# A change to a kernel

A Trainium2 kernel in Tile. Each change is traced through the code before it is run; then its result is given, and at the end why.

## The inputs

From the reference program:

~~~python
D_MODEL = 1024
BATCH = 1
SEQ = 1024
DEPTH = 1
GDN_HEAD_K = 128
GDN_HEAD_V = 128
GDN_HEADS = D_MODEL // GDN_HEAD_V
GDN_CONV = 4
GDN_CHUNK = 64
GDN_QK_DIM = GDN_HEADS * GDN_HEAD_K
GDN_V_DIM = GDN_HEADS * GDN_HEAD_V
GDN_CONV_DIM = 2 * GDN_QK_DIM + GDN_V_DIM
ATT_HEAD_DIM = 128
ATT_HEADS = D_MODEL // ATT_HEAD_DIM
ATT_KV_HEADS = 2
ATT_Q_DIM = ATT_HEADS * ATT_HEAD_DIM
ATT_KV_DIM = ATT_KV_HEADS * ATT_HEAD_DIM
IDX_HEADS = 8
IDX_DIM = 64
TOPK_MAX = 256
Q_BLOCK = 128
ROPE_THETA = 500000.0
ROPE_FRACTION = 4
D_FF = 4 * D_MODEL
EPS = 1e-6
IN_SPLITS = (GDN_CONV_DIM, GDN_V_DIM, GDN_HEADS, GDN_HEADS,
             ATT_Q_DIM, ATT_KV_DIM, ATT_KV_DIM,
             IDX_HEADS * IDX_DIM, IDX_DIM, IDX_HEADS,
             D_MODEL, D_MODEL)
IN_PROJ_DIM = (GDN_CONV_DIM + GDN_V_DIM + 2 * GDN_HEADS + ATT_Q_DIM + 2 * ATT_KV_DIM
               + IDX_HEADS * IDX_DIM + IDX_DIM + IDX_HEADS + 2 * D_MODEL)
kernel_name = "hybrid_gdn_dsa_gated_merge"
def setup_inputs(seed: int = 0) -> dict:
    key = jax.random.key(seed)
    ks = jax.random.split(key, 14)
    f32 = jnp.float32
    def gain(k, n):
        return 1.0 + 0.02 * jax.random.normal(k, (DEPTH, n), f32)
    x = jax.random.normal(ks[0], (BATCH, SEQ, D_MODEL), f32)
    norm_mix_g = gain(ks[1], D_MODEL)
    w_in = jax.random.normal(ks[2], (DEPTH, D_MODEL, IN_PROJ_DIM), f32) * D_MODEL ** -0.5
    conv_w = jax.random.normal(ks[3], (DEPTH, GDN_CONV, GDN_CONV_DIM), f32) * GDN_CONV ** -0.5
    a_log = jnp.log(jax.random.uniform(ks[4], (DEPTH, GDN_HEADS), f32, 1.0, 16.0))
    dt = jnp.exp(jax.random.uniform(ks[5], (DEPTH, GDN_HEADS), f32, math.log(1e-3), math.log(1e-1)))
    dt_bias = dt + jnp.log(-jnp.expm1(-dt))
    gdn_norm_g = gain(ks[6], GDN_HEAD_V)
    q_norm_g = gain(ks[7], ATT_HEAD_DIM)
    k_norm_g = gain(ks[8], ATT_HEAD_DIM)
    w_out = jax.random.normal(ks[9], (DEPTH, D_MODEL, D_MODEL), f32) * D_MODEL ** -0.5
    norm_mlp_g = gain(ks[10], D_MODEL)
    w_mlp_up = jax.random.normal(ks[11], (DEPTH, D_MODEL, D_FF), f32) * D_MODEL ** -0.5
    w_mlp_down = jax.random.normal(ks[12], (DEPTH, D_FF, D_MODEL), f32) * D_FF ** -0.5
    return {"x": x, "norm_mix_g": norm_mix_g, "w_in": w_in, "conv_w": conv_w,
            "a_log": a_log, "dt_bias": dt_bias, "gdn_norm_g": gdn_norm_g,
            "q_norm_g": q_norm_g, "k_norm_g": k_norm_g, "w_out": w_out,
            "norm_mlp_g": norm_mlp_g, "w_mlp_up": w_mlp_up, "w_mlp_down": w_mlp_down}
def setup_inputs(seed=0):
    import zlib
    import numpy as np
    out = dict(_drawn_inputs(seed))
    spreads = {}
    factors = {'norm_mix_g': 3.883,
     'gdn_norm_g': 8.0,
     'q_norm_g': 8.0,
     'k_norm_g': 8.0,
     'norm_mlp_g': 11.997}
    for name, (base, spread) in spreads.items():
        noise = np.random.default_rng([zlib.crc32(name.encode()), seed]).standard_normal(out[name].shape)
        drawn = base * np.exp(spread * noise) if base else spread * noise
        out[name] = __import__('jax').numpy.asarray(drawn.astype(out[name].dtype))
    for name, factor in factors.items():
        out[name] = (out[name] * factor).astype(out[name].dtype)
    return out
~~~

## The kernel

This version passes the check below. Parts that the changes do not touch are left out, as marked.

~~~python
import math
from contextlib import ExitStack
import numpy as np
import concourse.bass as bass
import concourse.tile as tile
from concourse import mybir
F32 = mybir.dt.float32
F32R = mybir.dt.float32r
BF16 = mybir.dt.bfloat16
F16 = mybir.dt.float16
I32 = mybir.dt.int32
AF = mybir.ActivationFunctionType
OP = mybir.AluOpType
AX = mybir.AxisListType
PSUM = bass.MemoryType.PSUM
DRAM = bass.MemoryType.DRAM
P = 128
S = 1024
D = 1024
NB = S // P
KT = D // P
HALF = 512
H = 8
FF = 4096
EPS = 1e-6
TOPK = 256
EARLY = 3
NEG = -1.0e30
LOW = -1.0e38
BIG = 3.0e38
C_GK = 1024
C_GV = 2048
C_GZ = 3072
C_GA = 4096
C_GB = 4104
C_AQ = 4112
C_AK = 5136
C_AV = 5392
C_IQ = 5648
C_IK = 6160
C_IW = 6224
C_GATEA = 6232
C_GATEB = 7256
def body(tc, a, out, dbg=None):
    nc = tc.nc
    ctx = ExitStack()
    V, A, G, PE, SY = nc.vector, nc.scalar, nc.gpsimd, nc.tensor, nc.sync
    def pool(name, bufs=1, side=None, space=None):
        kw = {}
        if space is not None:
            kw["space"] = space
        elif side is not None:
            kw["side"] = side
        if space is not DRAM:
            kw["reuse_waits"] = "tile"
        es = ExitStack()
        p = es.enter_context(tc.tile_pool(name=name, bufs=bufs, **kw))
        return p, es
    def dump(name, ap):
        if dbg and name in dbg:
            SY.dma_start(dbg[name], ap)
# ... lines 62 to 68 left out
    G.memset(padl.tile([P, 32], F32, name="padl"), 0.0)
# ... lines 70 to 79 left out
    def slot(i, shape, dt):
        return w8.tile(shape, dt, name=f"w{i}")
    wv = Weave(tc)
    V_, A_, G_, PE_, SY_ = (wv.engine(e, n) for e, n in ((V, "V"), (A, "A"), (G, "G"), (PE, "PE"), (SY, "SY")))
    def rsq_w(pl, dst, src, n, tag):
        t = pl.tile([P, n], F32, name=tag + "t")
        V_.tensor_scalar(dst.bitcast(I32), src.bitcast(I32), -0.5, float(0x5F3759DF), op0=OP.mult, op1=OP.add)
        for _ in range(3):
            yield
            V_.scalar_tensor_tensor(t, dst, -0.5, src, op0=OP.mult, op1=OP.mult)
            yield
            V_.tensor_tensor(t, t, dst, op=OP.mult)
            yield
            V_.scalar_tensor_tensor(dst, t, 1.5, dst, op0=OP.add, op1=OP.mult)
# ... lines 94 to 99 left out
    NV = 96 + 8 + 8 + 1
    ident = cst.tile([P, P], F32, name="ident")
    vecs = cst.tile([P, NV], F32, name="vecs")
    g025 = cst.tile([P, 1], F32, name="g025")
    dtb = cst.tile([P, H], F32, name="dtb")
    alg = cst.tile([P, H], F32, name="alg")
    nss, nms, nr = (cst.tile([P, NB], F32, name=n) for n in ("nss", "nms", "nr"))
    halves = lambda t: [t[:, h, :] for h in range(2)]
    def hpair(nm, dt=F32R):
        return htp.tile([P, 2, HALF], dt, name=nm)
# ... lines 110 to 113 left out
    triu = ix.tile([P, P], F32, name="triu")
    ropeA = ix.tile([P, 2, NB, 32], F32, name="ropeA")
    ropeI = ix.tile([P, 2, NB, 16], F32, name="ropeI")
    ones = ix.tile([P, P], F32, name="ones")
    identr = ix.tile([P, P], F32R, name="identr")
    qng = ix.tile([P, P], F32, name="qng")
    kng = ix.tile([P, P], F32, name="kng")
    QD = dr.tile([S, H * P], F32, name="QD")
    KD = dr.tile([S, 2 * P], F32, name="KD")
    GC = dr.tile([H, S], F32, name="GC")
    XD = dr.tile([S, D], F32, name="XD")
    VD = dr.tile([S, 2 * P], F32, name="VD")
    xs, vrow = [], scp.tile([P, P], F32, name="tkcm")
    def load(u):
        if u == 0:
            raws[u] = ix.tile([P, KT, P], F32, name="iq", bufs=2)
            G_.memset(raws[u][:, :, 88:], 0.0)
        else:
            raws[u] = ix.tile([P, KT, 256], F32, name="wraw")
        for dst, src, n in units[u][1]:
            SY_.dma_start(raws[u][:, :, dst:dst + n], w_in[:, src:src + n].rearrange("(k p) c -> p k c", p=P))
    def loads():
        G_.memset(ones, 1.0)
        for half in range(2):
            if half == 0:
                ts = [ix.tile([P, NB, 256], F32, name="pj", bufs=2).rearrange("p a b -> p (a b)") for _ in range(2)]
                xs.extend(t[:, o:o + D] for t in ts for o in (0, D))
            else:
                xs.extend([slot(1, [P, D], F32), slot(5, [P, D], F32)]
                          + [ix.tile([P, D], F32, name="irl", bufs=2) for _ in range(2)])
# ... lines 144 to 164 left out
    def after(key):
        wv.add(0, later(wv.busy["SY"] + SY_LATENCY, key))
    def later(t, key):
        yield t - wv.now
        wv.done(*key)
    def warm():
        yield 1.0
        ps = pd.tile([P, 4, P], F32, name="dd")
        for i in range(96):
            if ("norm", 0) in wv.ev:
                break
            PE_.matmul(ps[:, i % 4, :], ones, ones, start=True, stop=True)
            yield 0.0
    def vectors():
        yield ("vrow",)
        pv = p1.tile([P, 4, P], F32, name="tp")
        PE_.transpose(pv[:, 0, :NV], vrow[:NV, :], ident[:NV, :NV])
        yield ("norm", 0)
        V_.tensor_copy(vecs, pv[:, 0, :NV])
        yield
        V_.tensor_scalar(g025, vecs[:, 112:113], 0.25, None, op0=OP.mult)
        wv.done("vecs")
    def norm1(half):
        bs = slice(half * 4, half * 4 + 4)
        for tb in range(4 * half, 4 * half + 4):
# ... lines 190 to 193 left out
            junk = scp.tile([P, S], BF16, name="tkeq")
# ... lines 195 to 215 left out
        for k in range(0, KT, 2):
            if k > 2 or half:
                yield ("ht", half - (k < 4), (k - 3) % KT)
            ps = ps_.tile([P, 2, HALF], F32, name="sq")
# ... lines 220 to 223 left out
    def ht_out(half, k, ps):
        g = vecs[:, 96 + k:97 + k]
        yield 0.2
        A_.activation(ht_hi[k][half], ps, AF.Copy, scale=g)
        yield
        V_.scalar_tensor_tensor(ht_lo[k][half], ps, g, ht_hi[k][half].bitcast(F32), op0=OP.mult, op1=OP.subtract)
        yield
        wv.done("ht", half, k)
# ... lines 232 to 258 left out
    def dense():
        jobs = [(0, 0), (1, 0), (0, 1), (1, 1), (1, 2)]
        jobs += [(u, t) for u in range(2, len(units)) for t in range(3 if u == 2 else 4)]
        for u, t2 in jobs:
# ... lines 263 to 265 left out
            if u == 0:
                if t2 == 0:
                    outs[u] = ix.tile([P, S], F32, name="misc")
                    wv.add(1, misc_post())
                ps = pd.tile([P, HALF], F32, name="dd")
# ... lines 271 to 282 left out
            if t2 == 0:
                if nm[0] == "i":
                    outs[u] = ix.tile([P, 6, 256], F32, name="iq", bufs=2)
                    wv.add(1, iq_post(u - 1, outs[u]))
                else:
                    if u > 4:
                        yield {5: ("score", 0), 6: ("stored", 3), 7: ("stored", 4), 8: ("score", 1)}[u]
                    outs[u] = ix.tile([P, NB, 256], F32, name="iq" if u in (5, 8) else "pj", bufs=2)
                    wv.add(3, proj_post(u, nm, outs[u]))
            ps = pd.tile([P, 2, 256], F32, name="dd")
# ... lines 293 to 307 left out
    def drain(dst, ps, key):
        yield 0.2
        A_.activation(dst, ps, AF.Copy)
        yield
        wv.done(*key)
    def rope(pl, v, tab, nb, b0, heads, hd, tag, eng):
        w = 2 * hd
        sw = pl.tile([P, nb, heads, w], F32, name=tag + "s")
        c_ = tab[:, 0, b0:b0 + nb, :]
        s_ = tab[:, 1, b0:b0 + nb, :]
        for hh in range(heads):
            yield
            eng.tensor_tensor(sw[:, :, hh, 0:hd], v[:, :, hh, hd:w], s_[:, :, 0:hd], op=OP.mult)
            eng.tensor_tensor(sw[:, :, hh, hd:w], v[:, :, hh, 0:hd], s_[:, :, hd:w], op=OP.mult)
            eng.tensor_tensor(v[:, :, hh, 0:w], v[:, :, hh, 0:w], c_, op=OP.mult)
            eng.tensor_tensor(v[:, :, hh, 0:w], v[:, :, hh, 0:w], sw[:, :, hh, :], op=OP.add)
    def col(name, pl=cst):
        return pl.tile([P, NB, H], F32, name=name)
    c64 = lambda t: t.rearrange("p b h -> p (b h)")
    gx, gt, gu, gl_, gd = (col(n, ix) for n in ("gx", "gt", "gu", "gl_", "gd"))
    aexp = cst.tile([P, H], F32, name="aexp")
    beta = col("beta")
    gc, ngc, eg, egl, egd = (col(n) for n in ("gc", "ngc", "eg", "egl", "egd"))
    iw = ix.tile([P, NB, H], F32, name="iw")
    mt = ix.tile([P, NB, P], F32, name="mt")
    kT = []
    def misc_post():
        misc = outs[0]
        for half in range(2):
            yield ("half", half)
            ps = p1.tile([P, 4, P], F32, name="tp")
# ... lines 339 to 348 left out
        khh = ix.tile([P, NB, P], F32R, name="irl", bufs=2)
        kll = ix.tile([P, NB, P], F32R, name="misc")
# ... lines 351 to 356 left out
        for nm, src in (("ikh", khh), ("ikl", kll)):
            t = ix.tile([P, S], F32R, name=nm)
            for half in range(2):
                ps = p1.tile([P, 4, P], F32, name="tp")
# ... lines 361 to 372 left out
        A_.activation(gt, gt, AF.Exp, scale=-1.0)
# ... lines 374 to 394 left out
        pg = p1.tile([P, 4, P], F32, name="tp")
        PE_.matmul(pg[:, 0, :64], triu, c64(gl_), start=True, stop=True)
        PE_.matmul(pg[:, 1, :64], ones, c64(gl_), start=True, stop=True)
        yield
        V_.tensor_copy(c64(gc), pg[:, 0, :64])
# ... lines 400 to 407 left out
        pg = p1.tile([P, 4, P], F32, name="tp")
        PE_.transpose(pg[:64, 0, :], c64(gx), ident)
        yield
        gr = ix.tile([64, P], F32, name="gt")
# ... lines 412 to 414 left out
    scores = {qb: mkp.tile([P, (qb + 1) * P], F32, name=f"sc{qb}") for qb in range(2, NB)}
    def iq_post(u, out):
# ... lines 417 to 423 left out
        def flush(n):
            while len(pend) > n:
                qb, hd, rl, n_ = pend.pop(0)
                sc = iw[:, qb, hd:hd + 1]
                if hd == 0:
                    V_.tensor_scalar(scores[qb], rl[:, :n_], sc, None, op0=OP.mult)
                else:
                    V_.scalar_tensor_tensor(scores[qb], rl[:, :n_], sc, scores[qb], op0=OP.mult, op1=OP.add)
                if hd == 7:
                    G_.affine_select(scores[qb][:, n_ - P:], scores[qb][:, n_ - P:], pattern=[[-1, P]],
                                     compare_op=OP.is_ge, fill=LOW, base=0, channel_multiplier=1)
                    wv.done("scores", qb)
        for qb in range(2, NB):
            n = (qb + 1) * P
            if qb % 2 == 0:
                yield
                qs = ix.tile([P, 2, 4, P], F32R, name="iqs", bufs=1)
                s_ = slice(qb - 2, qb)
                A_.activation(qs[:, :, :, 0:64], q[:, s_], AF.Copy)
                yield
                V_.tensor_tensor(qs[:, :, :, 64:128], q[:, s_], qs[:, :, :, 0:64].bitcast(F32), op=OP.subtract)
                yield
            ps = p1.tile([P, 4, P], F32, name="tp")
            for i in range(4):
                PE_.matmul(ps[:, i, :], qs[:, qb % 2, i, :], identr, start=True, stop=True)
            yield
            flush(1)
            qt = ix.tile([P, 4, P], F32R, name="iqt", bufs=2)
            A_.activation(qt, ps, AF.Copy)
            yield
            for i in range(4):
                pq = ps_.tile([P, S], F32, name="sq")
                for c0 in range(0, n, HALF):
                    c1 = min(n, c0 + HALF)
                    PE_.matmul(pq[:, c0:c1], qt[:, i, :], kT[0][:, c0:c1], start=True, stop=False)
                    PE_.matmul(pq[:, c0:c1], qt[:, i, :], kT[1][:, c0:c1], start=False, stop=True)
                yield
                flush(1)
                rl = ix.tile([P, S], F32, name="irl", bufs=2)
# ... lines 463 to 468 left out
    def proj_post(u, nm, t):
# ... lines 470 to 474 left out
        if nm != "av":
# ... lines 476 to 478 left out
            ss = ix.tile([P, NB, 2], F32, name="hss", bufs=2)
            for b in range(NB):
                yield "A"
                for hh in range(2):
                    junk = ix.tile([P, P], BF16, name="hj")
# ... lines 484 to 488 left out
            r = ix.tile([P, NB, 2], F32, name="hr", bufs=2)
# ... lines 490 to 500 left out
    MK = dr.tile([NB, P, S], BF16, name="MK")
    masks = {qb: scores[qb].bitcast(BF16)[:, :(qb + 1) * P] for qb in range(2, NB)}
    thr = scp.tile([P, 6], F32, name="thr")
    cand = scp.tile([P, 6], F32, name="cand")
    cnt = scp.tile([P, 6], F32, name="cnt")
    tmp = scp.tile([P, 6], I32, name="tki")
    def search(cs, act):
# ... lines 508 to 510 left out
        for bit in range(31, -1, -1):
# ... lines 512 to 515 left out
            if act is None:
                for qb in range(2, 6):
                    yield "V"
                    junk = scp.tile([P, S], F16, name="tkeq")
# ... lines 520 to 522 left out
            else:
                yield "A"
                n = (act + 1) * P
                junk = scp.tile([P, S], F16, name="tkcm")
                A_.activation(junk[:, :n], scores[act], AF.Sign, scale=-1.0, bias=cand[:, cs],
                              accum_out=cnt[:, cs])
                lim, cmp = float(n - 2 * TOPK), OP.is_le
# ... lines 530 to 541 left out
        nxt = scp.tile([P, 2], F32, name="nxt", bufs=2)
# ... lines 543 to 545 left out
        junk = scp.tile([P, S], F16, name="tkeq")
        V_.tensor_scalar(junk[:, :n], scores[act], thr[:, cs], None, op0=OP.is_gt, op1=OP.add, accum_out=cnt[:, cs])
        for p_, c0 in enumerate((0, HALF)):
            yield "V"
            c1 = min(n, c0 + HALF)
            big = scp.tile([P, HALF], F32, name="tkcm")
            V_.tensor_scalar(big[:, :c1 - c0], scores[act][:, c0:c1], thr[:, cs], BIG, op0=OP.is_le, op1=OP.mult)
            V_.tensor_tensor_reduce(out=big[:, :c1 - c0], in0=scores[act][:, c0:c1], in1=big[:, :c1 - c0],
                                    op0=OP.add, op1=OP.min, scale=1.0, scalar=BIG, accum_out=nxt[:, p_:p_ + 1])
        yield
        V_.tensor_tensor(nxt[:, 0:1], nxt[:, 0:1], nxt[:, 1:2], op=OP.min)
# ... lines 557 to 566 left out
    def select():
# ... lines 568 to 570 left out
        need = scp.tile([P, 6], F32, name="need")
        for qb in range(2, NB):
            yield "V"
            junk = scp.tile([P, S], F16, name="tkeq")
# ... lines 575 to 578 left out
        for qb in range(2, NB):
            n = (qb + 1) * P
            th = thr[:, qb - 2:qb - 1]
            eq = scp.tile([P, S], F16, name="tkeq")
            cum = scp.tile([P, S], F16, name="tkcm")
# ... lines 584 to 596 left out
        for qb in range(2):
            m = scp.tile([P, 2, P], BF16, name="tkcm")
# ... lines 599 to 610 left out
    wv.add(9, dense())
    for c in ((slice(0, 4), None), (slice(4, 5), 6), (slice(5, 6), 7)):
        wv.add(8, search(*c))
    wv.add(8, select())
    M1 = [dr.tile([4, P, S], F32, name=f"M1_{g}") for g in range(2)]
    SG = [dr.tile([4, P, S], F32, name=f"SG_{g}") for g in range(2)]
    ZA = [dr.tile([NB, 4, 32, 32], F32, name=f"ZA{h}") for h in range(H)]
    ZU = [dr.tile([NB * 4, 8, 4, 32], F32, name=f"ZU{h}") for h in range(H)]
    blk = lambda t, b: t[:, b * P:(b + 1) * P]
    st = [dict() for _ in range(H)]
    gunits = [(0, "k"), (0, "q"), (0, "v"), (1, "k")]
# ... lines 622 to 630 left out
    def wtile(kind, u):
        i = {"r": (2, 2), "h": (6, 0), "l": (7, 4)}[kind][u % 2]
        return slot(i, [P, KT, P], F32 if kind == "r" else F32R)
    def gload(u):
        h, c = gunits[u]
        c0 = cstart[c] + h * P
        graws[u] = wtile("r", u)
        SY_.dma_start(graws[u], w_in[:, c0:c0 + P].rearrange("(k p) c -> p k c", p=P))
# ... lines 639 to 658 left out
    def gdense():
        yield ("pdense", len(units) - 1)
        for u in range(len(gunits)):
# ... lines 662 to 665 left out
            for half in range(2):
                if u:
                    yield ("drained", u - 1, half)
                ps = pd.tile([P, HALF], F32, name="dd")
# ... lines 670 to 680 left out
    def gate(u):
# ... lines 682 to 686 left out
        for half in range(2):
            hs = slice(half * HALF, (half + 1) * HALF)
            yield ("half", (u, half))
            yield 0.2
            th = tp.tile([P, HALF], F32, name="th", bufs=2)
            A_.activation(th, cus[u, half], AF.Tanh, scale=0.5)
            yield
            if c == "b":
# ... lines 695 to 703 left out
    def conv(u):
# ... lines 705 to 710 left out
        cu = gq.tile([P, 3 + S], F32, name="cu", bufs=2)
# ... lines 712 to 728 left out
        o = (gq if c == "v" else gp).tile([P, S], F32, name={"k": "kt", "q": "qt", "v": "t4"}[c],
                                          bufs={"k": 3, "q": 2, "v": 1}[c])
        A_.activation(o, cu[:, 0:S], AF.Copy, scale=cw[0])
        for j in range(1, 4):
            yield
# ... lines 734 to 736 left out
        yield "A"
        A_.activation(cu[:, 0:S], o, AF.Tanh, scale=0.5)
        yield
        yield "V"
# ... lines 741 to 745 left out
    def cdrain(cu, u, half):
        yield 0.2
        A_.activation(cu[:, 3 + half * HALF:3 + (half + 1) * HALF], cus[u, half], AF.Copy)
        yield
        wv.done("drained", u, half)
    def keys(h):
# ... lines 752 to 756 left out
        es = gp.tile([P, NB, P], F32, name="es", bufs=3)
        am = gq.tile([P, NB, P], F32, name="am", bufs=2)
        um = slot(3, [P, NB, P], F32) if h % 3 == 2 else gp.tile([P, NB, P], F32, name="um", bufs=2)
# ... lines 760 to 763 left out
        kss = gp.tile([P, NB], F32, name="kss", bufs=2)
        yield from squares(kt, kss)
        yield dma
        for b in range(NB):
# ... lines 768 to 770 left out
            if b % 4 == 3:
                A_.activation(es[:, b - 3:b + 1, :], es[:, b - 3:b + 1, :], AF.Exp, scale=-1.0)
        rk = gp.tile([P, NB], F32, name="rk", bufs=2)
        ke = gp.tile([P, NB], F32, name="ke", bufs=2)
# ... lines 775 to 777 left out
        ck = gp.tile([P, NB], F32, name="ck", bufs=2)
        av = gp.tile([P, NB], F32, name="av", bufs=3)
        nb_ = gp.tile([P, NB], F32, name="nb", bufs=3)
# ... lines 781 to 787 left out
        for half in range(2):
            yield tt.ready
            ps, slot_ = tt.get()
            for i in range(4):
                b = half * 4 + i
                PE_.matmul(ps[:, i, :], blk(kt, b), blk(kt, b), start=True, stop=True)
            yield
            for i in range(4):
                b = half * 4 + i
                V_.scalar_tensor_tensor(am[:, b, :], ps[:, i, :], ck[:, b:b + 1], es[:, b, :],
                                        op0=OP.mult, op1=OP.mult)
                if i % 2:
                    yield
            tt.free(slot_)
        for half in range(2):
            hs = slice(half * 4, half * 4 + 4)
            G_.affine_select(es[:, hs, :], es[:, hs, :], pattern=[[0, 4], [1, P]], compare_op=OP.is_ge,
                             fill=0.0, base=0, channel_multiplier=-1)
        yield
        st[h].update(aq=es, am=am, av=av, nb=nb_, um=um)
        wv.done("keys", h)
        sx = gq.tile([P, 8, 32], F32, name="sx", bufs=1)
        stmp = gq.tile([P, 8, 32], F32, name="stmp", bufs=1)
# ... lines 811 to 813 left out
        for q in range(4):
            SY_.dma_start(ZA[h][:, q].rearrange("n r c -> r n c"),
                          am[32 * q:32 * q + 32, :, 32 * q:32 * q + 32])
        yield
        sa = um.rearrange("p n c -> p (n c)").rearrange("p (r c) -> p r c", r=32)
        for r in range(4):
            SY_.dma_start(sa[32 * r:32 * r + 32], ZA[h].rearrange("n q r c -> (n q) r c"))
# ... lines 821 to 827 left out
        for r in range(4):
            SY_.dma_start(ZU[h][:, :, r, :], sx[32 * r:32 * r + 32])
        G_.memset(um, 0.0)
        yield
        wv.done("zu", h)
        zu = ZU[h].rearrange("(n q) k r c -> q (k r) n c", q=4)
        for q in range(4):
            SY_.dma_start(um[32 * q:32 * q + 32, :, 32 * q:32 * q + 32], zu[q])
        yield
        wv.add(1, join(h))
    def squares(t, ss):
        for half in range(2):
# ... lines 840 to 844 left out
            for i in range(4):
                b = half * 4 + i
                junk = gp.tile([P, P], BF16, name="gj")
# ... lines 848 to 851 left out
    def decayed(h):
        if h > 1:
            yield ("scan", h - 2)
        kd = gp.tile([P, NB, P], F32, name="kd", bufs=2)
        for half in range(2):
# ... lines 857 to 861 left out
            for i in range(4):
                b = half * 4 + i
                A_.activation(kd[:, b, :], ps[:, i, :], AF.Copy, scale=egd[:, b, h:h + 1])
                if i % 2:
                    yield
# ... lines 867 to 869 left out
    def join(h):
        if h:
            yield ("join", h - 1)
        am, um = st[h]["am"], st[h]["um"]
        t64 = gq.tile([96, NB, 64], F32, name="t64", bufs=1)
        V_.memset(t64[0:32, :, 32:64], 0.0)
        for q, o in ((0, 0), (1, 32), (2, 0)):
            V_.transpose(t64[32 * q:32 * q + 32, :, o:o + 32], um[32 * q:32 * q + 32, :, 32 * q:32 * q + 32])
        yield
        ys = am[:, :, 96:128]
        yp = pj_.tile([P, NB, 32], F32, name="jj")
        for p_ in range(2):
            lo_, hi_ = slice(64 * p_, 64 * p_ + 32), slice(64 * p_ + 32, 64 * p_ + 64)
            for b in range(NB):
                PE_.matmul(yp[lo_, b, :], am[hi_, b, lo_], um[hi_, b, hi_], start=True, stop=True,
                           tile_position=(64 * p_ + 32, 64 * p_))
        yield
        for p_ in range(2):
            lo_ = slice(64 * p_, 64 * p_ + 32)
            A_.activation(ys[lo_], yp[lo_], AF.Copy)
        yield
        xp = pj_.tile([P, NB, 32], F32, name="jj")
        for p_ in range(2):
            lo_ = slice(64 * p_, 64 * p_ + 32)
            for b in range(NB):
                PE_.matmul(xp[lo_, b, :], t64[lo_, b, 0:32], ys[lo_, b, :], start=True, stop=True,
                           tile_position=(64 * p_, 64 * p_))
        for b in range(NB):
            PE_.matmul(xp[32:64, b, :], ys[0:32, b, :], t64[0:32, b, 0:32], start=True, stop=True,
                       tile_position=(0, 32))
        yield
        for p_ in range(2):
            lo_, hi_ = slice(64 * p_, 64 * p_ + 32), slice(64 * p_ + 32, 64 * p_ + 64)
            A_.activation(um[lo_, :, hi_], xp[lo_], AF.Copy, scale=-1.0)
        A_.activation(t64[32:64, :, 0:32], xp[32:64], AF.Copy, scale=-1.0)
        yield
        y6 = am[0:64, :, 64:128]
        yp = pj_.tile([P, NB, 64], F32, name="jj")
        for b in range(NB):
            PE_.matmul(yp[0:64, b, :], am[64:128, b, 0:64], um[64:128, b, 64:128], start=True, stop=True,
                       tile_position=(64, 0))
        yield
        A_.activation(y6, yp[0:64], AF.Copy)
        yield
        xp = pj_.tile([P, NB, 64], F32, name="jj")
        for b in range(NB):
            PE_.matmul(xp[0:64, b, :], t64[0:64, b, :], y6[:, b, :], start=True, stop=True, tile_position=(0, 0))
        yield
        A_.activation(um[0:64, :, 64:128], xp[0:64], AF.Copy, scale=-1.0)
# ... lines 919 to 921 left out
    def queries(h):
# ... lines 923 to 927 left out
        qss = st[h]["qss"] = gp.tile([P, NB], F32, name="qss", bufs=3)
        yield from squares(qt, qss)
        for half in range(2):
            hs = slice(half * 4, half * 4 + 4)
            yield tt.ready
            ps, slot_ = tt.get()
            for i in range(4):
                b = half * 4 + i
                PE_.matmul(ps[:, i, :], blk(kt, b), blk(qt, b), start=True, stop=True)
            yield
            V_.tensor_tensor(aq[:, hs, :], ps, aq[:, hs, :], op=OP.mult)
# ... lines 939 to 941 left out
    def values(h):
# ... lines 943 to 947 left out
        vv = gp.tile([P, NB, P], F32, name="vv", bufs=2)
        for half in range(2):
# ... lines 950 to 954 left out
            for i in range(4):
                b = half * 4 + i
                A_.activation(vv[:, b, :], ps[:, i, :], AF.Copy, scale=av[:, b:b + 1])
                if i % 2:
                    yield
# ... lines 960 to 962 left out
    def scan(h):
        yield ("queries", h)
        yield ("values", h)
        yield ("decayed", h)
        if h:
            yield ("scan", h - 1)
        d = st[h]
        kt, kd, aq, vv, qt, um, nb_ = (d[k] for k in ("kt", "kd", "aq", "vv", "qt", "um", "nb"))
        oo = vv
        oss = gp.tile([P, NB], F32, name="oss", bufs=2)
        d["oss"] = oss
        sta = None
        for b in range(NB):
            p_o = po.tile([P, 2, P], F32, name="oo")
            if b:
                p_ks = pc.tile([P, P], F32, name="cc")
                PE_.matmul(p_ks, blk(kt, b), sta, start=True, stop=True)
                PE_.matmul(p_o[:, 0, :], blk(qt, b), sta, start=True, stop=True)
                yield
                r = gp.tile([P, P], F32, name="sr", bufs=1)
                V_.scalar_tensor_tensor(r, p_ks, nb_[:, b:b + 1], vv[:, b, :], op0=OP.mult, op1=OP.add)
                qs = gp.tile([P, P], F32, name="sqs", bufs=1)
                A_.activation(qs, p_o[:, 0, :], AF.Copy, scale=eg[:, b, h:h + 1])
                yield
            else:
                r = vv[:, b, :]
            p_v = pc.tile([P, P], F32, name="cc")
            PE_.matmul(p_v, um[:, b, :], r, start=True, stop=True)
            yield
            vn = gp.tile([P, P], F32, name="svn", bufs=2)
            A_.activation(vn, p_v, AF.Copy)
            yield
            if b < NB - 1:
                p_s = pc.tile([P, P], F32, name="cc")
                PE_.matmul(p_s, kd[:, b, :], vn, start=True, stop=True)
            PE_.matmul(p_o[:, 1, :], aq[:, b, :], vn, start=True, stop=True)
            yield
            if b < NB - 1:
                sn = gp.tile([P, P], F32, name="sst", bufs=2)
                if b:
                    V_.scalar_tensor_tensor(sn, sta, egl[:, b, h:h + 1], p_s, op0=OP.mult, op1=OP.add)
                else:
                    V_.tensor_copy(sn, p_s)
                sta = sn
            if b:
                V_.tensor_tensor(oo[:, b, :], p_o[:, 1, :], qs, op=OP.add)
            else:
                V_.tensor_copy(oo[:, b, :], p_o[:, 1, :])
            yield
            junk = gp.tile([P, P], BF16, name="gj")
            A_.activation(junk, oo[:, b, :], AF.Square, accum_out=oss[:, b:b + 1])
        wv.done("scan", h)
        wv.add(4, output(h))
    def output(h):
        yield ("gate", (h, "a"))
        oss, qss, oo, og = (st[h][k] for k in ("oss", "qss", "vv", "kt"))
        fo = gp.tile([P, NB], F32, name="fo", bufs=2)
        fe = gp.tile([P, NB], F32, name="fe", bufs=2)
# ... lines 1021 to 1028 left out
        for half in range(2):
# ... lines 1030 to 1033 left out
            yield
            hs = slice(half * HALF, (half + 1) * HALF)
            V_.scalar_tensor_tensor(og[:, hs], ps.rearrange("p a b -> p (a b)"), g025, zzs[h][:, hs],
                                    op0=OP.mult, op1=OP.mult)
# ... lines 1038 to 1054 left out
    po, po_es = pool("po", bufs=1, space=PSUM)
    pj_, pj_es = pool("pj", bufs=1, space=PSUM)
    wv.done("gp")
    wv.run(until=("join", H - 1))
# ... lines 1059 to 1063 left out
    kTh = [pB.tile([P, S], F32R, name=f"kTh{g}") for g in range(2)]
    kTl = [pB.tile([P, S], F32R, name=f"kTl{g}") for g in range(2)]
    vh = [pB.tile([P, NB, P], F32R, name="vh0"), None]
    vl = [pB.tile([P, NB, P], F32R, name="vl0"), None]
    ATT = [(qb, g) for qb in (0, 7, 1, 6, 2, 3, 5, 4) for g in range(2)]
    first = 1 - ATT[-1][0] // 4
    NA = len(ATT)
    xslot = (3, 1, 2, 5, 6, 7, 0, 4)
    x1, lds, woh, wol = {}, {}, {}, {}
    def kprep():
        for half in range(2):
            t = slot(1, [P, 4, 256], F32)
            SY_.dma_start(t, KD.rearrange("(b p) c -> p b c", p=P)[:, half * 4:half * 4 + 4, :])
            hs = slice(half * HALF, (half + 1) * HALF)
            yield
            for g in range(2):
# ... lines 1080 to 1091 left out
    def vprep(g):
        t = slot(1, [P, NB, P], F32)
        SY_.dma_start(t, VD.rearrange("(b p) c -> p b c", p=P)[:, :, g * P:(g + 1) * P])
        yield
        yield "A"
        A_.activation(vh[g], t, AF.Copy)
        yield
        G_.tensor_tensor(vl[g], t, vh[g].bitcast(F32), op=OP.subtract)
        yield
        wv.done("V", g)
    def loadq():
        for idx, (qb, g) in enumerate(ATT):
            if idx > 1:
                yield ("qt", idx - 2)
            ql = pB.tile([P, 4, P], F32, name="ql", bufs=2)
            SY_.dma_start(ql, QD[qb * P:(qb + 1) * P, g * HALF:(g + 1) * HALF].rearrange("p (h d) -> p h d", h=4))
            lds["q", idx] = ql
            if g == 0:
                if idx > 3:
                    yield ("smax", idx - 3)
                mk = pB.tile([P, S], BF16, name="mk", bufs=2)
# ... lines 1113 to 1117 left out
    def loadm():
        for idx, (qb, g) in enumerate(ATT):
            if idx < 2:
                yield ("gate", (4 * g + 3, "b"))
            else:
                yield ("merged", idx - 2)
            ts = slice(qb * P, (qb + 1) * P)
            for nm, src in (("sg", SG), ("m1", M1)):
                lds[nm, idx] = pA.tile([P, 4, P], F32, name=nm, bufs=2)
                SY_.dma_start(lds[nm, idx], src[g][:, :, ts].rearrange("h p c -> p h c"))
            yield
            wv.done("ml", idx)
    def loadx():
        for j in range(NB):
            yield ("wosplit", j)
            qb = ATT[2 * j][0]
            x1[qb] = slot(xslot[j], [P, D], F32)
            SY_.dma_start(x1[qb], x[qb * P:(qb + 1) * P, :])
            yield
            wv.done("x", qb)
    def wout_weights():
# ... lines 1139 to 1144 left out
        for k in range(KT):
            wo_ = halves(hpair(f"hh{k}")), halves(hpair(f"hl{k}"))
            for c in range(2):
                cs = slice(c * HALF, (c + 1) * HALF)
                woh[k, c], wol[k, c] = wo_[0][c], wo_[1][c]
                A_.activation(woh[k, c], stage[k][:, cs], AF.Copy)
# ... lines 1151 to 1153 left out
    def score():
        npr = 0
        for idx, (qb, g) in enumerate(ATT):
# ... lines 1157 to 1165 left out
            qh = pB.tile([P, 4, P], F32R, name="qh", bufs=2)
            qlo = pB.tile([P, 4, P], F32R, name="qlo", bufs=2)
# ... lines 1168 to 1172 left out
            for i in range(4):
                if npr >= 7:
                    yield ("pv", (npr - 7) // 4)
                pi = pA.tile([P, S], F32, name="pr", bufs=7)
                npr += 1
                mx = pA.tile([P, 2], F32, name="mx", bufs=8)
                cuts = [(c0, min(n, c0 + HALF)) for c0 in range(0, n, HALF)]
                for c, (c0, c1) in enumerate(cuts):
                    yield ss.ready
                    s_, slot_ = ss.get()
                    ce = max(c1, c0 + 256)
                    PE_.matmul(s_[:, :ce - c0], qh[:, i, :], kTh[g][:, c0:ce], start=True, stop=False)
                    PE_.matmul(s_[:, :ce - c0], qh[:, i, :], kTl[g][:, c0:ce], start=False, stop=False)
                    PE_.matmul(s_[:, :ce - c0], qlo[:, i, :], kTh[g][:, c0:ce], start=False, stop=True)
                    wv.add(2, reduce(idx, i, c, slot_, s_, pi, mx, c0, c1, c == len(cuts) - 1))
                    yield 0.0
        wv.done("scored")
    def reduce(idx, i, c, slot_, s_, pi, mx, c0, c1, end):
        qb, g = ATT[idx]
        yield 0.2
        V_.tensor_tensor_reduce(out=pi[:, c0:c1], in0=s_[:, :c1 - c0], in1=lds["m", qb][:, c0:c1], op0=OP.add,
                                op1=OP.max, scale=P ** -0.5, scalar=LOW, accum_out=mx[:, c:c + 1])
        yield
        ss.free(slot_)
        if not end:
            return
        if i == 3:
            wv.done("smax", idx)
        n = (qb + 1) * P
        nm = pA.tile([P, 2], F32, name="nm", bufs=8)
# ... lines 1203 to 1209 left out
        if i % 2:
            A_.activation(pi[:, :n], pi[:, :n], AF.Copy, scale=mx[:, 0:1])
        else:
            V_.tensor_scalar(pi[:, :n], pi[:, :n], mx[:, 0:1], None, op0=OP.mult)
# ... lines 1214 to 1216 left out
    def values_out():
        for idx, (qb, g) in enumerate(ATT):
# ... lines 1219 to 1223 left out
            o_ = pO.tile([P, 4, P], F32, name="o")
# ... lines 1225 to 1244 left out
    def psplit(idx, kb, pf, slot_):
        yield 0.2
        ph = pA.tile([P, HALF], F32R, name="ph", bufs=2)
        pl = pA.tile([P, HALF], F32R, name="pl", bufs=2)
        A_.activation(ph, pf, AF.Copy)
        yield
        V_.tensor_tensor(pl, pf, ph.bitcast(F32), op=OP.subtract)
        ptr.free(slot_)
        yield
        lds["ph", kb % 2] = ph, pl
        wv.done("ph", idx, kb)
    def merge(idx, o_):
# ... lines 1257 to 1266 left out
        mm = pM.tile([P, 2, 4, P], F32R, name=f"m{17 + idx % 2}")
# ... lines 1268 to 1275 left out
    def wout():
        yield ("drained", last, 1)
        for idx, (qb, g) in enumerate(ATT):
            yield ("mm", idx)
            mh, ml = lds["mm", idx]
            if g == 0:
                if idx:
                    yield ("x1", ATT[idx - 1][0])
                pw = [pd.tile([P, HALF], F32, name="dd") for _ in range(2)]
# ... lines 1285 to 1296 left out
    def residual(qb, pw):
        yield ("x", qb)
        yield 0.2
        for c in range(2):
            cs = slice(c * HALF, (c + 1) * HALF)
            V_.tensor_tensor(x1[qb][:, cs], x1[qb][:, cs], pw[c], op=OP.add)
        yield
# ... lines 1304 to 1306 left out
        junk = tp.tile([P, D], BF16, name="th", bufs=2)
        A_.activation(junk, x1[qb], AF.Square, accum_out=nss[:, qb:qb + 1])
# ... lines 1309 to 1311 left out
    def norm_out(half, k, ps, ring, slot_):
        yield 0.2
        A_.activation(h2h[k, half], ps, AF.Copy)
        yield
        V_.tensor_tensor(h2l[k, half], ps, h2h[k, half].bitcast(F32), op=OP.subtract)
        ring.free(slot_)
        yield
        wv.done("h2k", half, k)
    def norm2():
        for tb in range(4):
            yield ("ss", first * 4 + tb)
        bs = slice(first * 4, first * 4 + 4)
        V_.tensor_scalar(nms[:, bs], nss[:, bs], 1.0 / D, EPS, op0=OP.mult, op1=OP.add)
        yield
# ... lines 1326 to 1329 left out
        for c in range(2):
            ys = [x1[first * 4 + i][:, c * HALF:(c + 1) * HALF] for i in range(4)]
            for i in range(4):
                V_.tensor_scalar(ys[i], ys[i], nr[:, first * 4 + i:first * 4 + i + 1], None, op0=OP.mult)
            yield
            for k in range(4 * c, 4 * c + 4):
# ... lines 1336 to 1338 left out
                for i in range(4):
                    PE_.transpose(ps[:, i * P:(i + 1) * P], ys[i][:, (k % 4) * P:(k % 4 + 1) * P], ident)
                wv.add(1, norm_out(first, k, ps, ring, slot_))
    wv.add(1, kprep())
# ... lines 1343 to 1354 left out
    vh[1] = pA.tile([P, NB, P], F32R, name="vh1")
    vl[1] = pA.tile([P, NB, P], F32R, name="vl1")
# ... lines 1357 to 1363 left out
    wv.run(until=("scored",))
    wv.shared = True
    wv.run(until=("smax", NA - 1))
    pB_es.close()
    h2p, h2_es = pool("h2", side="left")
    mq, mq_es = pool("mq", side="left")
    for j in range(4):
        th, tl = (h2p.tile([P, 2, HALF], F32R, name=f"{n}{j}") for n in ("ha", "la"))
# ... lines 1372 to 1375 left out
    NP = FF // (2 * P)
    tok = lambda t: t ^ first
    mp = None
    def mslot(i, shape, dt=F32):
        return (mq if i < 3 else pM if i > 16 else mp).tile(shape, dt, name=f"m{i}")
    UP = ("p1", "p2", "p3", "p6", "p7", "p5", "p4")
    SEQ = [(q, p) for q in range(4) for p in UP[:2]]
    SEQ += [(q, p) for p in UP[2:5] for q in range(3)] + [(q, p) for q in range(3) for p in UP[5:]]
    SEQ += [(3, p) for p in UP[2:]] + [(q, p) for q in range(4, NP) for p in UP]
    NSEQ = len(SEQ)
    OS = (2, 10, 11, 12, 13)
    OR = len(OS)
    uraw, uop = {}, {}
    RS = lambda q: (8, 9) if q == 2 else ((6, 7) if q == 1 or q > 2 and q % 2 == 0 else (0, 1))
# ... lines 1390 to 1404 left out
    def up_early(t):
        yield t - wv.now
        for j in range(2):
            yield "A"
            for k in range(4):
                A_.activation(uraw["early"][:, j, k, :], uraw["early"][:, j, k, :], AF.Copy,
                              scale=vecs[:, 104 + 4 * j + k:105 + 4 * j + k])
            yield
            wv.done("early", j)
# ... lines 1414 to 1447 left out
    def up_low(q, p, x_, o, t):
        yield t - wv.now
        yield "V"
        V_.tensor_tensor(o[:, 1], x_, o[:, 0].bitcast(F32), op=OP.subtract)
        yield
        wv.done("uop", q, p)
        if p == UP[-1]:
            wv.done("rfree", q)
# ... lines 1456 to 1517 left out
    def rounded(m, k, ps, ring, slot_):
        hi, lo = comb[m, k]
        yield 0.2
        yield "A"
        A_.activation(hi, ps, AF.Copy)
        yield
        yield "V"
        V_.tensor_tensor(lo, ps, hi.bitcast(F32), op=OP.subtract)
        ring.free(slot_)
        yield
        wv.done("T", m, k)
    def product(n):
# ... lines 1530 to 1532 left out
        ps = pd.tile([P, HALF], F32, name="dd") if n % 4 < 2 else pO.tile([P, HALF], F32, name="o")
# ... lines 1534 to 1591 left out
    def squared(q, x_, o):
        A_.activation(x_, x_, AF.Relu)
        yield
        A_.activation(x_, x_, AF.Square)
        yield
        yield from stored_hidden(q, o)
    PROD = (((0, 0), (1, 1)), ((0, 0),), ((0, 1), (1, 1)), ((1, 0),), ((1, 0), (1, 1)), ((1, 1),), ((0, 1),))
    GROUPS = [(0, 8), (8, 8)]
    NG = len(GROUPS)
    ORDER = [(1, 0, 2, 5, 3, 4, 6), (0, 2, 4, 5, 1, 3, 6)]
    HD = [dr.tile([7, J, P, HALF], F32, name=f"HD{g}") for g, (_, J) in enumerate(GROUPS)]
    group = lambda q: next(g for g, (q0, J) in enumerate(GROUPS) if q0 <= q < q0 + J)
    def put(q, p, t):
        g = group(q)
        SY_.dma_start(HD[g][p, q - GROUPS[g][0]], t)
        wv.add(0, later(wv.busy["SY"] + SY_LATENCY, ("put", q, p)))
    def stored_hidden(q, out_):
        at = {(0, 0): 1, (0, 1): 2, (1, 0): 0, (1, 1): 3}
# ... lines 1610 to 1641 left out
    AS = (3, 4, 0, 1, 11)
    BS = {(1, 0): (17, 6, 7, 8), (0, 0): (5, 18, 12, 13), (1, 1): ("hh4", "hh5", "hl4", "hl5"),
          (0, 1): ("hh6", "hh7", "hl6", "hl7")}
    SOPS = (("ha0", "la0"), ("ha1", "la1"), ("hh0", "hl0"), ("hh2", "hl2"))
    TOPS = (("ha2", "la2"), ("ha3", "la3"), ("hh1", "hl1"), ("hh3", "hl3"))
    UNITS = [(g, p, u) for g, (_, J) in enumerate(GROUPS) for p in ORDER[g] for u in range(J // 2)]
    LAST = {"h": 7, "hh0": 5, "hh1": 5, "hh2": 4, "hh3": 4, "hh4": 3, "hh5": 3, "hl4": 3, "hl5": 3, "hh6": 2, "hh7": 2,
            "hl6": 2, "hl7": 2, "ha0": 7, "ha1": 7, "ha2": 6, "ha3": 6}
    def freed(i):
        if i in LAST:
            return ("updone", NSEQ - LAST[i])
        n = next((n for n in range(NSEQ - 1, NSEQ - 1 - OR, -1) if OS[n % OR] == i), None)
        if n is not None:
            return ("updone", n)
        for q in range(NP - 1, -1, -1):
            if i in RS(q) and q != 2:
                return ("rfree", q)
            if i in hset(q):
                return ("hst", q)
    def place4(i, shape=[P, 2, HALF], dt=F32):
        if isinstance(i, int):
            return mslot(i, shape, dt)
        return (htp if i[0] == "h" and i[1] in "hl" else h2p).tile(shape, dt, name=i)
    def a_loads():
        for m, (g, p, u) in enumerate(UNITS):
            q0 = GROUPS[g][0] + 2 * u
            for q in (q0, q0 + 1):
                yield ("put", q, p)
            yield freed(AS[m]) if m < len(AS) else ("aread", m - len(AS))
            araw[m] = mslot(AS[m % len(AS)], [P, 2, HALF])
            SY_.dma_start(araw[m], HD[g][p, 2 * u:2 * u + 2].rearrange("j p c -> p j c"))
            after(("a", m))
# ... lines 1674 to 1699 left out
    def hidden_ops():
        for m in range(len(UNITS)):
            yield ("a", m)
            yield from split("s", m, araw[m], "V")
            wv.done("aread", m)
    def down_ops():
        for m, (g, p, u) in enumerate(UNITS):
            k, c = ((0, 0), (1, 0), (0, 1), (1, 0), (0, 1), (0, 0), (1, 1))[p]
            yield ("b", g, k, c, u) if p in (0, 1, 6) else ("tsum", g, (3, 4, 1, 2)[p - 2], u)
            yield from split("t", m, braw[g, k, c, u], "V" if m % 2 or m + 4 >= len(UNITS) else "G")
            wv.done("tused", g, p, u)
            if p > 2:
                wv.done("bfree", g, k, c, u)
    def down_sums(g):
        sums = [(3, (0, 1), (1, 1), (0, 1), OP.subtract, None), (2, (0, 0), (0, 1), (0, 0), OP.add, 0),
                (4, (1, 0), (0, 0), (1, 0), OP.subtract, 1), (1, (0, 1), (1, 1), (0, 0), OP.subtract, 2)]
# ... lines 1716 to 1726 left out
    def banks(n):
        return [pd.tile([P, HALF], F32, name="dd") if i < 2 else pO.tile([P, HALF], F32, name="o") for i in range(4)]             if n % 2 else [(ptr, ss)[i // 2].get()[0] for i in range(4)]
    place = lambda t, c, tb: acc[t, tb][:, c * HALF:(c + 1) * HALF]
    def x_loads():
        for t in range(2):
            yield ("col", 4) if t == 0 else ("updone", NSEQ - 1)
            for tb in range(4):
                q = 4 * tok(t) + tb
                acc[t, tb] = slot(xslot[ATT2.index(q)], [P, D], F32)
                SY_.dma_start(acc[t, tb], XD[q * P:(q + 1) * P, :])
                wv.add(0, later(wv.busy["SY"] + 10.0, ("xr", t, tb)))
                yield
    def basis():
        for tb in range(4):
            yield ("xr", 0, tb)
            wv.done("acc", tb)
        for tb in range(4):
            yield ("xr", 1, tb)
            turned(tb)
            yield
            wv.done("acc2", tb)
    def turned(tb):
        for t, c in ((0, 1), (1, 0)):
            V_.tensor_tensor(place(t, c, tb), place(1, 1, tb), place(t, c, tb), op=OP.subtract)
    def down(g):
        U = GROUPS[g][1] // 2
# ... lines 1753 to 1794 left out
    def mlp():
        yield ("wout",)
        for n in range(NSEQ):
            yield from product(n)
        for g in range(NG):
            yield from down(g)
# ... lines 1801 to 1821 left out
SY_LATENCY = 2.5
class Weave:
    def __init__(self, tc):
        self.tc, self.now, self.idle, self.t = tc, 0.0, 0.0, 0.0
        self.busy, self.last, self.ev, self.chains = {}, {}, {}, []
        self.shared, self.port = False, []
    def engine(self, eng, name):
        return _Ordered(self, eng, name)
    def add(self, prio, gen):
        self.chains.append([prio, len(self.chains), gen, self.now, None, self.now])
    def done(self, *key):
        self.ev[key] = self.now
    def issue(self, name, ins, dur, lat, port=False):
        prev = self.last.get(name)
        if prev is not None:
            self.tc.add_manual_dep(ins.ins, prev, mybir.DependencyInfo(
# ... lines 1838 to 1854 left out
        while self.chains and (until is None or until not in self.ev):
# ... lines 1856 to 1892 left out
class Ring:
    def __init__(self, pool, shape, name, bufs):
        self.pool, self.shape, self.name, self.bufs, self.n, self.freed = pool, shape, name, bufs, 0, set()
    def ready(self):
        return self.n < self.bufs or self.n - self.bufs in self.freed
    def get(self):
        self.n += 1
        return self.pool.tile(self.shape, F32, name=self.name, bufs=self.bufs), self.n - 1
    def free(self, i):
        self.freed.add(i)
class _Ordered:
    def __init__(self, wv, eng, name):
        self.wv, self.eng, self.name = wv, eng, name
    def port(self, op, args, kw):
        if self.name == "G":
            return op != "memset"
        ins = [t for t in args[1:] if hasattr(t, "shape")] + [kw[k] for k in ("in0", "in1") if k in kw]
        if op in ("tensor_tensor", "scalar_tensor_tensor", "tensor_tensor_reduce"):
            return sum(t.space != PSUM for t in ins if t.shape[1:] != (1,)) > 1
        return op in ("tensor_scalar", "tensor_copy") and ins[0].space != PSUM and "accum_out" not in kw
# ... lines 1913 to 1947 left out
    def table(f):
        ang = np.arange(S, dtype=np.float32)[:, None] * np.array(f, np.float32)[None, :]
        cs, sn = np.cos(ang), np.sin(ang)
        t = np.stack([np.concatenate([cs, cs], 1), np.concatenate([-sn, sn], 1)]).astype(np.float32)
        return np.ascontiguousarray(t.reshape(2, NB, P, -1).transpose(2, 0, 1, 3))
# ... lines 1953 to 1960 left out
_INS = ["x", "norm_mix_g", "w_in", "conv_w", "a_log", "dt_bias", "gdn_norm_g", "q_norm_g", "k_norm_g",
        "w_out", "norm_mlp_g", "w_mlp_up", "w_mlp_down"]
def kernel(**inputs):
# ... lines 1964 to 1969 left out
    for n, v in host.items():
        v = np.ascontiguousarray(v)
        arrays[f"in_{n}_dram"] = v
        aps[n] = nc.dram_tensor(f"in_{n}_dram", v.shape, mybir.dt.from_np(v.dtype), kind="ExternalInput").ap()
    o = nc.dram_tensor("out_0_dram", (1, S, D), F32, kind="ExternalOutput").ap()
# ... lines 1975 to 1979 left out
~~~

## The check

Each version is built for the chip and then run in the instruction-level simulator with its race detector on. The run must end, and the outputs must be finite and agree with the reference within bounds. A version can fail by a data race, a semaphore race, a deadlock, NaN or inf, wrong values, a read of memory that it has not written, or a refusal by the build. The simulator fills memory that was never written with NaN and refuses most reads of bytes that still belong to an earlier tile. Tile gives a tile its slot at its first write; tiles of one tag take their slots in the order in which the code first writes them, while other ready work may be reordered; a deadlock over slots is found when the kernel is built.

## Change 1, to the kernel above

~~~diff
--- before.py
+++ after.py
@@ -877,45 +877,54 @@
             V_.transpose(t64[32 * q:32 * q + 32, :, o:o + 32], um[32 * q:32 * q + 32, :, 32 * q:32 * q + 32])
         yield
         ys = am[:, :, 96:128]
-        yp = pj_.tile([P, NB, 32], F32, name="jj")
+        par = lambda t, e: t.rearrange("p (n e) c -> p n e c", e=2)[:, :, e]
+        yp = pj_.tile([P, 2 * NB, 32], F32, name="jj")
+        for b in range(NB):
+            for p_ in range(2):
+                lo_, hi_, c_ = slice(64 * p_, 64 * p_ + 32), slice(64 * p_ + 32, 64 * p_ + 64), 64 * p_ + 32 * (b % 2)
+                PE_.matmul(yp[c_:c_ + 32, b, :], am[hi_, b, lo_], um[hi_, b, hi_], start=True, stop=True,
+                           tile_position=(64 * p_ + 32, c_))
+        yield
         for p_ in range(2):
-            lo_, hi_ = slice(64 * p_, 64 * p_ + 32), slice(64 * p_ + 32, 64 * p_ + 64)
-            for b in range(NB):
-                PE_.matmul(yp[lo_, b, :], am[hi_, b, lo_], um[hi_, b, hi_], start=True, stop=True,
-                           tile_position=(64 * p_ + 32, 64 * p_))
-        yield
-        for p_ in range(2):
-            lo_ = slice(64 * p_, 64 * p_ + 32)
-            A_.activation(ys[lo_], yp[lo_], AF.Copy)
-        yield
-        xp = pj_.tile([P, NB, 32], F32, name="jj")
-        for p_ in range(2):
-            lo_ = slice(64 * p_, 64 * p_ + 32)
-            for b in range(NB):
-                PE_.matmul(xp[lo_, b, :], t64[lo_, b, 0:32], ys[lo_, b, :], start=True, stop=True,
-                           tile_position=(64 * p_, 64 * p_))
+            for e in range(2):
+                lo_, c_ = slice(64 * p_, 64 * p_ + 32), 64 * p_ + 32 * e
+                A_.activation(par(ys[lo_], e), par(yp[c_:c_ + 32, :NB], e), AF.Copy)
+        yield
+        xp = pj_.tile([P, 2 * NB, 32], F32, name="jj")
         for b in range(NB):
-            PE_.matmul(xp[32:64, b, :], ys[0:32, b, :], t64[0:32, b, 0:32], start=True, stop=True,
-                       tile_position=(0, 32))
-        yield
-        for p_ in range(2):
-            lo_, hi_ = slice(64 * p_, 64 * p_ + 32), slice(64 * p_ + 32, 64 * p_ + 64)
-            A_.activation(um[lo_, :, hi_], xp[lo_], AF.Copy, scale=-1.0)
-        A_.activation(t64[32:64, :, 0:32], xp[32:64], AF.Copy, scale=-1.0)
+            for p_ in range(2):
+                lo_, c_ = slice(64 * p_, 64 * p_ + 32), 64 * p_ + 32 * (b % 2)
+                PE_.matmul(xp[c_:c_ + 32, b, :], t64[lo_, b, 0:32], ys[lo_, b, :], start=True, stop=True,
+                           tile_position=(64 * p_, c_))
+            c_ = 32 + 64 * (b % 2)
+            PE_.matmul(xp[c_:c_ + 32, NB + b, :], ys[0:32, b, :], t64[0:32, b, 0:32], start=True, stop=True,
+                       tile_position=(0, c_))
+        yield
+        for e in range(2):
+            for p_ in range(2):
+                lo_, hi_, c_ = slice(64 * p_, 64 * p_ + 32), slice(64 * p_ + 32, 64 * p_ + 64), 64 * p_ + 32 * e
+                A_.activation(par(um[lo_, :, hi_], e), par(xp[c_:c_ + 32, :NB], e), AF.Copy, scale=-1.0)
+            c_ = 32 + 64 * e
+            A_.activation(par(t64[32:64, :, 0:32], e), par(xp[c_:c_ + 32, NB:], e), AF.Copy, scale=-1.0)
         yield
         y6 = am[0:64, :, 64:128]
         yp = pj_.tile([P, NB, 64], F32, name="jj")
         for b in range(NB):
-            PE_.matmul(yp[0:64, b, :], am[64:128, b, 0:64], um[64:128, b, 64:128], start=True, stop=True,
-                       tile_position=(64, 0))
-        yield
-        A_.activation(y6, yp[0:64], AF.Copy)
+            c_ = 64 * (b % 2)
+            PE_.matmul(yp[c_:c_ + 64, b, :], am[64:128, b, 0:64], um[64:128, b, 64:128], start=True, stop=True,
+                       tile_position=(64, c_))
+        yield
+        for e in range(2):
+            A_.activation(par(y6, e), par(yp[64 * e:64 * e + 64], e), AF.Copy)
         yield
         xp = pj_.tile([P, NB, 64], F32, name="jj")
         for b in range(NB):
-            PE_.matmul(xp[0:64, b, :], t64[0:64, b, :], y6[:, b, :], start=True, stop=True, tile_position=(0, 0))
-        yield
-        A_.activation(um[0:64, :, 64:128], xp[0:64], AF.Copy, scale=-1.0)
+            c_ = 64 * (b % 2)
+            PE_.matmul(xp[c_:c_ + 64, b, :], t64[0:64, b, :], y6[:, b, :], start=True, stop=True,
+                       tile_position=(0, c_))
+        yield
+        for e in range(2):
+            A_.activation(par(um[0:64, :, 64:128], e), par(xp[64 * e:64 * e + 64], e), AF.Copy, scale=-1.0)
         yield
         wv.done("join", h)
         wv.add(0, scan(h))
~~~

### Trace

1. The diff is one hunk inside `join(h)`; its parts in order:
 a. A view `par(t, e)` that picks blocks n with parity e.
 b. First `yp` grows from [P,8,32] to [P,16,32] fp32 (tag "jj", pool `pj_`, PSUM, bufs=1). Loop order becomes b outer, p_ inner. Output partitions become c_ = 64·p_ + 32·(b%2), tile_position (64·p_+32, c_).
 c. Evacuation into `ys` becomes four ScalarE copies by (p_, e).
 d. First `xp` grows to [P,16,32]; loop b outer, p_ inner, tile_position (64·p_, c_); the third product moves to columns NB+b, partitions 32+64·(b%2).
 e. Evacuation into `um` and `t64` by parity, six copies.
 f. Second `yp` [P,8,64]: output at partitions 64·(b%2), tile (64, c_); two copies.
 g. Second `xp`: output at 64·(b%2), tile (0, c_); two copies.
 No semaphores are written by hand.

2. Space. 16·32·4 = 2048 B per partition, one bank. The tag already held [P,8,64] fp32 = 2048 B. No growth. Does it overflow? No: still one bank.

3. The view. `rearrange("p (n e) c -> p n e c", e=2)[:, :, e]` on an 8-block operand yields [p, 4, c], blocks e, e+2, e+4, e+6. For `ys` (32 of 128 columns, block step 128 elements) the view steps 256 elements within a row; dim 0 stays the partition dim. Splitting one dim needs no contiguity. On `xp[..., NB:]` the view takes columns NB+e, NB+e+2, and since NB=8 is even the parity of NB+b equals that of b.

4. Part b by hand. b=0: p_=0 writes partitions 0:32, column block 0, operands at partitions 32:64, tile (32,0); p_=1 writes 64:96, operands 96:128, tile (96,64). b=1: p_=0 writes 32:64, tile (32,32); p_=1 writes 96:128, tile (96,96). b=4: as b=0, block 4. b=7: as b=1, block 7. Row position matches operand start, column position matches output start, as the Trainium skill, "TensorE: Matmul & The Clock Gate", requires. Each matmul has start=True and stop=True, so the cleared written-bits harm nothing; no accumulation occurs.

5. Part c. (p_=0,e=0) reads `yp[0:32]` even blocks, written at b even, p_=0, into `ys[0:32]` even blocks. (0,1) reads 32:64 odd blocks into `ys[0:32]` odd. (1,0) reads 64:96 even into `ys[64:96]`. (1,1) reads 96:128 odd into `ys[64:96]`. All read bytes were written; columns 8..15 of `yp` are never read (`:NB`). Copies from 32:64 to 0:32 and from 96:128 to 64:96 are new: ScalarE input and output start at different partitions. Both starts are quadrant-aligned with 32 partitions; the Trainium skill does not say whether ScalarE may shift partitions. This stays open as a possible refusal.

6. Part d. b=0: tile (0,0) writes 0:32 block 0; tile (64,64) writes 64:96 block 0; tile (0,32) writes 32:64 block 8. b=1: tile (0,32) writes 32:64 block 1; tile (64,96) writes 96:128 block 1; third product c_=96, tile (0,96), writes 96:128 block 9. b=7: (0,32) block 7, (64,96) block 7, (0,96) block 15 on 96:128. Do any two outputs share bytes? Blocks 0..7 versus 8..15 are disjoint, and within 0..7 each (quadrant, block) is written once. Values are not overwritten.

7. Bank × quadrant sharing in d. For odd b, quadrant 3 (96:128) of the single bank is written by `tile_position=(64, 96)` and, as the very next TensorE instruction, by `tile_position=(0, 96)`. These are row tiles 64 and 0, same 32×32 tiling mode, same bank, same quadrant, different columns. Can they be in flight together? The Trainium skill, "TensorE: Matmul & The Clock Gate", states that matmuls on different row groups overlap, starting a few ns apart, though they start and end in program order. The Trainium skill, "PSUM — Partial Sum Buffer", states that two TensorE writes from different row tiles of one tiling mode into one bank × quadrant collide, at disjoint columns too, with an error from 4 fp32 columns up; these write 32. Tile gives two TensorE instructions on one tile queue order only, and both write the same tile `xp`. `Weave.issue` adds a manual edge to the previous instruction on the engine; its class is in lines left out, and the printed lines show no wait. No `yield` stands between the two matmuls. In the passing code each quadrant of `xp` had one row tile: 0:32 from row 0, 64:96 from row 64, 32:64 from row 0. The change brings two row tiles into quadrant 3 at b = 1, 3, 5, 7. Finding: a PSUM bank conflict in every `join`, from h=0 onward.

8. The same test on the other parts. Part b: quadrants 0 and 1 come only from row 32, quadrants 2 and 3 only from row 96. Part d quadrant 1: row 0 both for odd-b first products and even-b third products; quadrants 0 and 2 have one row tile each. Part f: all row 64, columns 0 or 64. Part g: all row 0. Different column tiles on disjoint partitions of one bank are allowed. Only quadrant 3 in d conflicts.

9. Part e. (e=0,p_=0) reads `xp[0:32,:8]` even into `um[0:32,:,32:64]`; (0,1) reads 64:96 even into `um[64:96,:,96:128]`; `t64[32:64]` even from `xp[32:64, 8:]` even, written at even b. (1,0) reads 32:64 odd; (1,1) reads 96:128 odd; `t64` odd from `xp[96:128, 8:]` odd, written at odd b. Every read has a writer, and mapping matches the old one. These copies are cross-engine with TensorE and get semaphores from Tile.

10. Parts f and g. b even writes 0:64, b odd 64:128, block b; copies read `yp[0:64]` even and `yp[64:128]` odd into `y6`, and likewise `xp` into `um[0:64,:,64:128]`. Written before read; the 64:128 → 0:64 shift is the same open point as step 5. `y6` overwrites `ys[0:64]` only after part d read it, ordered by tracked dependences on `am`.

11. Slots. Four "jj" tiles are still written and released in sequence with bufs=1, so no slot cycle arises.

12. Weighing. The indices give the right values. The partition shift on ScalarE might be refused at build, but no rule shown forbids it, so it is only possible. The row-tile conflict in quadrant 3 between `(64, 96)` and `(0, 96)` is present on every schedule, with back-to-back matmuls and no wait in the printed lines. The forecast is a data race, a PSUM bank conflict; the chance of a pass rests on the detector not modelling row tiles.

Verdict before the run: it fails with a data race (chance of passing: 25 in 100).

### Result

The version failed with a data race.

~~~text
PsumBankConflict: PSUM bank conflict (core 0): PE WRITE(jj_4405) and the earlier PE WRITE(jj_4405) both use PSUM bank 7, partitions 96-127, and nothing orders them: the earlier instruction is PE instruction #2446 and engine PE is only synchronized with PE instructions through #2433. PSUM collision: two Tensor Engine matmuls from different row tiles (stationary operands at SBUF partitions 64 and 0, tiling mode 32x32) write the same PSUM bank quadrant (partitions 96-127 and 96-127) without ordering. The PE array runs different row tiles of one tiling mode concurrently; on trn2 this is NRT error 1004 (PSUM_COLLISION) at 4 or more fp32 columns per matmul and silently wrong sums at 1-2 columns.
Prior Instruction I-4410 :  PE Matmult out=[dt.float32@jj_4405_set+49184:[[512, 32], [1, 32]]] in=[dt.float32@am_3271_set+65760:[[1024, 32], [1, 32]], dt.float32@t64_4347_set+32832:[[512, 32], [1, 32]]] start_tensor_calc=True stop_tensor_calc=True tile_size=(32, 32) tile_position=(64, 96) 
Current Instruction I-4411 :  PE Matmult out=[dt.float32@jj_4405_set+49440:[[512, 32], [1, 32]]] in=[dt.float32@t64_4347_set+64:[[512, 32], [1, 32]], dt.float32@am_3271_set+224:[[1024, 32], [1, 32]]] start_tensor_calc=True stop_tensor_calc=True tile_size=(32, 32) tile_position=(0, 96) 
~~~

## Trying a fix

Step 7 found this: PE instructions I-4410, `tile_position=(64, 96)`, and I-4411, `(0, 96)`, write bank 7, partitions 96-127, of `jj_4405`. Putting the odd third products at partitions 0-31 reserves quadrants 2 and 3 for row tile 64 and leaves row tile 0 the others.

~~~diff
--- before.py
+++ after.py
@@ -897,5 +897,5 @@
                 PE_.matmul(xp[c_:c_ + 32, b, :], t64[lo_, b, 0:32], ys[lo_, b, :], start=True, stop=True,
                            tile_position=(64 * p_, c_))
-            c_ = 32 + 64 * (b % 2)
+            c_ = 32 - 32 * (b % 2)
             PE_.matmul(xp[c_:c_ + 32, NB + b, :], ys[0:32, b, :], t64[0:32, b, 0:32], start=True, stop=True,
                        tile_position=(0, c_))
@@ -905,5 +905,5 @@
                 lo_, hi_, c_ = slice(64 * p_, 64 * p_ + 32), slice(64 * p_ + 32, 64 * p_ + 64), 64 * p_ + 32 * e
                 A_.activation(par(um[lo_, :, hi_], e), par(xp[c_:c_ + 32, :NB], e), AF.Copy, scale=-1.0)
-            c_ = 32 + 64 * e
+            c_ = 32 - 32 * e
             A_.activation(par(t64[32:64, :, 0:32], e), par(xp[c_:c_ + 32, NB:], e), AF.Copy, scale=-1.0)
         yield
~~~

Row tile 0 now writes only partitions 0-63 of the first `xp`, and row tile 64 only 64-127. Odd third products use columns 9, 11, 13 and 15 at partitions 0-31, disjoint from columns 0-7, and the matching copy reads exactly those. The bank total is unchanged. The remaining risk is a later fault in parts f and g or in the shifted ScalarE copies, which the first failure may have hidden; a pass is likely. Chance of passing: 90 in 100.

The patched version passed the check.

The run confirms that the collision is gone, that the results agree with the reference, and that the shifted ScalarE copies and parts f and g run in the simulator; the patched version was not run on a chip. The patch cures the fault without adding order. It gives up only column tile 96 for row tile 0's odd third products; the rest of the change stays. In each of the four `jj` tiles every quadrant now has a single row tile.

## Why change 1 failed

The rule, stated by the message and by the PSUM page that step 7 names: different row tiles of one tiling mode must not write one bank × quadrant unordered, even at disjoint columns. The original kernel was protected by giving each quadrant of the first `xp` one row tile. Rows 0 and 64 still share the bank in different quadrants; that page's AWS quote bars this when both access the bank at the same time, and the simulator's pass settles nothing there. The failing version can collide on a chip too: the message gives error 1004 for matmuls of this width (not run there).

The trace in hindsight. The forecast was right, by the real cause. Steps 6 and 7 decided it and hold: step 6 placed the blocks and step 7 found the two row tiles back to back in one quadrant. Step 7 left open the edge class, which is in left-out lines of `Weave.issue`; the message shows that nothing orders the pair. The doubt of steps 5 and 10, ScalarE copies between different start partitions, is settled for the build and the simulator: the patched version keeps `par(yp[c_:c_ + 32, :NB], e)` into `ys[lo_]` and passes. The trace named no second fault, and the run showed none.

To carry over. When a change moves the operand or output partitions of tiled matmuls that share one PSUM tile, list for each 32-partition quadrant of the bank which row tiles (first number of `tile_position`) write it. Two row tiles of one tiling mode in one quadrant of a bank with no wait or explicit drain between them can collide, even at disjoint columns.
